# A change to a kernel

A Trainium2 kernel in raw Bass. Each change is traced through the code before it is run; then its result is given, and at the end why.

## The inputs

From the reference program:

~~~python
D_MODEL = 2048
BATCH = 1
SEQ = 256
DEPTH = 1
CHUNK = 64
N_MEM = 256
N_BRANCH = 3
D_CONV = D_MODEL // 2
CONV_WIDTH = 31
ATTN_HEAD_DIM = 64
D_ATTN = D_MODEL // 2
N_ATTN_HEADS = D_ATTN // ATTN_HEAD_DIM
LEFT_CHUNKS = 8
BAND = LEFT_CHUNKS + 1
MAX_REL = 256
N_MEM_HEADS = 4
D_MEM = D_MODEL // 2
MEM_HEAD_DIM = D_MEM // N_MEM_HEADS
D_FF = ((8 * D_MODEL // 3 + 255) // 256) * 256
FFN_CONV_WIDTH = 3
D_IN = 2 * D_CONV + 3 * D_ATTN + D_MEM + N_BRANCH * D_MODEL
SPLITS = (2 * D_CONV, 2 * D_CONV + 3 * D_ATTN, 2 * D_CONV + 3 * D_ATTN + D_MEM)
EPS = 1e-6
NEG_INF = -1e30
HEAD_DIM = 64
N_MIXERS = 4
HEADS_PER_MIXER = 8
GROUP_WIDTH = HEADS_PER_MIXER * HEAD_DIM
MIX_WIDTH = N_MIXERS * GROUP_WIDTH
N_HEADS_TOTAL = N_MIXERS * HEADS_PER_MIXER
SCALE = HEAD_DIM ** -0.5
REL_BUCKETS = 32
REL_MAX_DIST = 2048
DILATED_CONFIGS = ((128, 1), (512, 4), (2048, 16))
SWA_WINDOW = 128
SWA_KV_HEADS = 2
MOBA_BLOCK = 256
MOBA_TOPK = 3
NSA_KV_HEADS = 2
NSA_CMP_BLOCK = 32
def setup_inputs(seed=0):
    out = dict(first_inputs(seed))
    for name, value in second_inputs(seed + 1).items():
        if name != "x":
            out[name + "_2"] = value
    return out
def setup_inputs(seed=0):
    import zlib
    import numpy as np
    out = dict(_drawn_inputs(seed))
    spreads = {}
    factors = {'mem_norm_g': 7.987,
     'gate_b': 2.787,
     'conv_b': 2.804,
     'conv_ln_b': 5.496,
     'rel_bias': 4.691,
     'ffn_conv_b': 2.709,
     'norm1_g_2': 8.0,
     'norm2_g_2': 3.362,
     'nsa_pe_k_2': 8.0,
     'nsa_cmp_w1_k_2': 2.932,
     'nsa_cmp_w2_k_2': 2.779,
     'sinks_2': 64.0,
     'mix_norm_g_2': 8.0,
     'final_g_2': 7.968}
    for name, (base, spread) in spreads.items():
        noise = np.random.default_rng([zlib.crc32(name.encode()), seed]).standard_normal(out[name].shape)
        drawn = base * np.exp(spread * noise) if base else spread * noise
        out[name] = __import__('jax').numpy.asarray(drawn.astype(out[name].dtype))
    for name, factor in factors.items():
        out[name] = (out[name] * factor).astype(out[name].dtype)
    return out
~~~

## The kernel

This version passes the check below. Parts that the changes do not touch are left out, as marked.

~~~python
from contextlib import ExitStack, contextmanager
import numpy as np
import concourse.bass as bass
from concourse import mybir
F32 = mybir.dt.float32
F32R = mybir.dt.float32r
U32 = mybir.dt.uint32
ALU = mybir.AluOpType
ACT = mybir.ActivationFunctionType
AX = mybir.AxisListType
P = 128
S = 256
D = 2048
DC = D // P
# ... lines 15 to 21 left out
NE = 16
EPS = 1e-6
NEG = -1e30
NCMP = (S - 32) // 16 + 1
RAW = 4
SPL = 4
AHEAD = SPL - 1
# ... lines 29 to 44 left out
OWN = owners()
NT = len(OWN)
BASE = {}
_at = 0
for _name, _n, _ in PHASES:
    BASE[_name] = _at
# ... lines 51 to 92 left out
class Tile:
    def __init__(self, k, i=None, n=0, body=None):
        self.k, self.i, self.n, self.body = k, i, n, k if body is None else body
    def __add__(self, m):
        return Tile(self.k + m, self.i, self.n, self.body)
    def plus(self, value, slope):
        return value if self.i is None else value + slope * self.i
    def count(self):
        return self.plus(self.k + 1, self.n)
    def emptied(self, who):
        if self.i is None:
            return OWN[:max(self.k + 1, 0)].count(who)
        each = OWN[self.body:self.body + self.n].count(who)
        if each == 0:
            return OWN[:self.k + 1 + self.n].count(who)
        return OWN[:self.k + 1 + self.n].count(who) - each + each * self.i
# ... lines 109 to 170 left out
SECOND = second_tiles()
def second_slots():
    out, at = [], 0
    for kind, _, c in SECOND:
        out.append(at)
        at = at if (kind == "quad" and c < 3) or (kind == "three" and c < 2) else 1 - at
# ... lines 177 to 201 left out
NORMS = [("mem", 16), ("x", 16), ("lnmean", 8), ("lnvar", 8), ("ffn", 16), ("final", 16),
         ("norm1", 16), ("mixb", 4), ("mixd", 4), ("mixa", 4), ("mixc", 4), ("norm2", 16), ("final2", 16)]
NORM_AT = {n: k for k, (n, _) in enumerate(NORMS)}
FAST = ["ffn", "norm1", "norm2"]
# ... lines 206 to 209 left out
RUN = ["mem", "x", "ffn", "final", "norm2", "final2"]
GROUPS = {n: 3 if n in RUN else 0 if n in ("lnmean", "norm1") else k // 4 for n, k in NORMS}
SQ_AT, _at = {}, 0
for _name, _ in NORMS:
    SQ_AT[_name] = _at
    _at += GROUPS[_name]
ROOTS = ["mem", "x", "lnvar", "ffn", "norm1", "final", "mixb", "mixd", "mixa", "mixc", "norm2", "final2"]
ROOT_AT = {n: k for k, n in enumerate(ROOTS)}
# ... lines 218 to 222 left out
    _at += _n
def split_end(name):
# ... lines 225 to 230 stand in the diff
          cmpmask_d, tab_d, sinks_d, rbias_d, router_d, gd_d, w2_d, pe_d, grp_d, tri_d, out, fbias_d):
    with ExitStack() as ctx:
# ... lines 233 to 243 left out
        raw = sb("raw", [P, RAW, 2048])
        w_hi = sb("w_hi", [P, SPL, 2048], F32R)
        w_lo = sb("w_lo", [P, SPL, 2048], F32R)
# ... lines 247 to 251 left out
        ones = sb("ones", [P, P])
        ident = sb("ident", [P, P])
        small = sb("small", [P, 912])
        rstd = sb("rstd", [P, S])
        var = sb("var", [P, S])
        mod = sb("mod", [P, 96])
        scale1 = sb("scale1", [P, DC])
        scale2 = sb("scale2", [P, DC])
# ... lines 260 to 263 left out
        psT = ps("psT", [P, 2, 1024])
        psY = ps("psY", [P, 4, 512])
        psS = psY[:, 0:2, :]
        psP = psY[:, 2, :]
        psO = psY[:, 3, :]
        psN = psO[:, 0:S]
        psF = psY[:, 2, 0:S]
        psM = psO[:, S:2 * S]
        landed = [sem(f"tile_landed{s}") for s in range(RAW)]
        hi_done, lo_done, used = sem("tile_hi_done"), sem("tile_lo_done"), sem("tile_multiplied")
        emptied = {"A": sem("sums_emptied_act"), "D": sem("sums_emptied_dve")}
        L = {n: sem(f"loaded_{n}") for n in
             ("par", "par_mem", "mem0", "mem1", "mem2", "mem3", "x", "x_again", "ident", "tables", "sinks", "cmp", "gd", "router", "crow")}
        names = ["ones_set", "squares_ready", "sums_part", "variance_ready", "std_ready", "normed_ready",
                 "act_hi_ready", "act_lo_ready", "scores_ready", "max_ready", "exp_ready", "recip_ready",
                 "probs_ready", "probs_transposed", "probs_copied", "pv_ready", "head_out", "centered",
# ... lines 280 to 287 stand in the diff
                 "gate_lower", "gate_whole", "up_lower", "scattered", "scatter_added", "output_stored", "final_ready", "masks_set", "c_act",
                 "mean_sums", "lanes_added", "ffn_lower", "ffn_y", "gates_half", "lower_copied", "lower_pairs", "gated_product", "gate_done", "glu_done", "wo_added", "pool_step", "last_squares", "gain_squares", "gain_lanes",
                 "gain_last_squares", "gain_sums", "rstd_ready", "normed_pairs", "tail_chunk",
                 "carried", "pre_ready", "rstd_columns", "rstd_columns_copied", "conv_lane", "centred_lane", "first_hi", "first_lo"]
        W = {n: sem(n) for n in names}
# ... lines 293 to 301 left out
        def chunks(a, n):
            return pool[:, a:a + n, :]
        def flat(a, n):
            return pool[:, a:a + n, :].rearrange("p c s -> p (c s)")
        X, MEMX, KM, VM = 0, 16, 32, 40
        QM, Q, CV = 48, 56, 64
        K, V = 16, 24
        SQ = 64
# ... lines 310 to 313 left out
        H = 32
        ADA, CROW = (0, 8, 62), 52
        US, YS, HF = 20, 25, 48
# ... lines 317 to 329 stand in the diff
        def one(name, src, c):
# ... lines 331 to 340 left out
        zero = col(1)
# ... lines 342 to 345 left out
        aff = col(2 * NE)
        w8, m8, g8 = col(8), col(16), col(16)
        score, emask, picked = col(2 * NE), col(2 * NE), col(2 * NE)
        pair, gi2, one_hot, gid, best = col(8), col(2), col(8), col(4), col(4)
        cw, cw_big, cw_sum, in_group, rank8, rank, key = col(8), col(8), col(2), col(8), col(8), col(2), col(6)
        cs = col(12)
        rcol = col(2)
        iota = col(NE)
        warm_root = col(1)
# ... lines 355 to 447 left out
                    sp.dma_start(raw[:, t.k % RAW, :], tiles[group[s] * 48 + (BASE["moe"] + 12 * j + 4 * part + k)])\
# ... lines 449 to 463 left out
        def _(act):
# ... lines 465 to 524 left out
            def last_square(name, c, src, sq):
                if c == 0:
                    act.wait_ge(W["lanes_added"], 3 * RUN.index(name) + 2)
                nc.scalar.activation(pool[:, sq + 4 + c, :], pool[:, src + 12 + c, :], ACT.Square)\
                    .then_inc(W["last_squares"], 1)
            def gain_square(g, c):
# ... lines 531 to 534 left out
                if g == 3:
                    ins.then_inc(W["gain_last_squares"], 1)
# ... lines 537 to 549 stand in the diff
            def std(name):
                act.wait_ge(W["variance_ready"], NORM_AT[name] + 1)
                nc.scalar.activation(var[:, :], var[:, :], ACT.Sqrt).then_inc(W["std_ready"], 1)
            def hi(name, src, dst, bias=None, pre=None, part=None):
                for c in range(SPLIT_AT[name][1]) if part is None else part:
                    if pre:
                        act.wait_ge(W["normed_ready"], PRE_AT[pre] + c + 1)
                    nc.scalar.activation(a_hi[:, dst + c, :], one(name, src, c), ACT.Identity,
                                         bias=zero if bias is None else bias[:, c:c + 1])\
                        .then_inc(W["act_hi_ready"], 1)
            def attend(units, at, scratch, ticks=None):
                n = len(units)
                for u in range(n + 3) if ticks is None else ticks:
# ... lines 563 to 571 left out
                    if u < n:
                        unit, slot = units[u], (at + u) % 2
                        act.wait_ge(W["max_ready"], at + u + 1)
                        for qt in range(2):
# ... lines 576 to 581 left out
                            if unit["kind"] == "sink":
                                h = unit["head"]
                                last = nc.scalar.activation(esink[:, j:j + 1], nmx[:, j:j + 1], ACT.Exp,
                                                            bias=sinks[:, h:h + 1])
# ... lines 586 to 842 left out
            for n, (kind, dest, x) in enumerate(SECOND):
# ... lines 844 to 870 left out
                elif kind == "rows":
# ... lines 872 to 877 left out
                    else:
                        nc.scalar.activation(pool[:, dest, :], sums, ACT.Copy, scale=x).then_inc(emptied["A"], 1)
                elif kind == "quad" and x == 3:
                    token_sums(t + -3, SLOT2[n], dest)
                for m in "bdac":
# ... lines 883 to 891 stand in the diff
                    group_squares("norm2", g, H, SQ)
                for c in range(4 * g, 4 * g + 4):
                    if g == 3:
                        if c < 15:
                            act.wait_ge(W["tail_chunk"], 3 + c - 11)
                        else:
                            act.wait_ge(emptied["D"], OWN[:BASE["moe"]].count("D"))
# ... lines 899 to 911 stand in the diff
                                     psT[:, n % 4 // 2, 512 * (n % 2):512 * (n % 2) + 512], ACT.Copy)\
                    .then_inc(W["tokens_copied"], 1)
            t = Tile(BASE["moe"])
            wait(act, used, (t + -SPL).count())
            for p in range(4):
                if p < 3:
                    act.wait_ge(expert_piece[p], 16)
                else:
                    act.wait_ge(landed[t.k % RAW], 16 * (t.k // RAW + (t.k % RAW > 1)))
                nc.scalar.activation(w_hi[:, t.k % SPL, 512 * p:512 * p + 512], raw[:, t.k % RAW, 512 * p:512 * p + 512],
                                     ACT.Copy).then_inc(W["expert_hi"] if p < 3 else hi_done, 1)
            for k in range(1, AHEAD):
                split(Tile(BASE["moe"] + k))
            act.wait_ge(W["perms_turned"], 1)
            pairs = psS.rearrange("p a b -> p (a b)")
            nc.scalar.activation(pt_r[:, :, :].rearrange("p c s -> p (c s)"), pairs[:, 0:3 * S], ACT.Copy)
            nc.scalar.activation(cs, pairs[:, 3 * S:3 * S + 12], ACT.Copy).then_inc(W["perms_copied"], 1)
# ... lines 929 to 949 left out
            def expert_hi(e):
# ... lines 951 to 1052 left out
        def _(pe):
            def idle_products(n, into=None):
                for _ in range(n):
                    nc.tensor.matmul(psS[:, 1, 0:P] if into is None else into, ones[:, :], ones[:, :],
                                     start=True, stop=True)
# ... lines 1058 to 1067 left out
            def chunk_split(name, k):
                if name:
                    pe.wait_ge(W["act_lo_ready"], SPLIT_AT[name][0] + k + 1)
# ... lines 1071 to 1210 left out
            def run_sums(name, sq=SQ, lane=LANE, into=psN):
                run_lane(name, lane, into)
                for c in range(4):
                    run_last(name, c, sq, into)
# ... lines 1215 to 1347 left out
                    nc.tensor.matmul(psN, ones[:, :], pool[:, SQLN, :], start=True, stop=True).then_inc(W["sums_part"], 2)
# ... lines 1349 to 1425 left out
            def narrow(n, fresh=None, part=range(DC)):
                for k in part:
                    chunk_split(fresh, k)
                    wh, wl = hh[:, k * n:k * n + n], hl[:, k * n:k * n + n]
                    nc.tensor.matmul(psO[0:n, 0:S], wh, a_hi[:, k, :], start=k == 0, stop=False)
                    nc.tensor.matmul(psO[0:n, 0:S], wh, a_lo[:, k, :], start=False, stop=False)
                    last = nc.tensor.matmul(psO[0:n, 0:S], wl, a_hi[:, k, :], start=False, stop=k == DC - 1)
                return last
            def narrow_turned(n, src):
                for tt in range(2):
                    last = nc.tensor.transpose(psO[:, S + tt * n:S + tt * n + n], pool[0:n, src, tt * P:tt * P + P],
                                               ident[0:n, 0:n])
                return last
# ... lines 1439 to 1528 left out
            for n in range(len(SECOND)):
# ... lines 1530 to 1537 left out
                if n == 7:
                    pe.wait_ge(W["gd_lo"], 1)
                    pe.wait_ge(W["variance_ready"], NORM_AT["norm1"] + 1)
                    narrow(24).then_inc(W["gd_sums"], 1)
                if n == 9:
                    pe.wait_ge(W["gd_sigmoid"], 1)
                    narrow_turned(24, GSIG).then_inc(W["gd_turned"], 1)
                    pe.wait_ge(W["gd_ready"], 1)
                    pe.wait_ge(W["cmp_ready"], 2)
# ... lines 1547 to 1556 stand in the diff
                tt = n % 2
# ... lines 1558 to 1575 stand in the diff
                tri = flat(TRI, 1)[:, P:2 * P]
                nc.tensor.matmul(psP[:, 0:4], ones[:, :], one_hot[:, 0:4], start=True, stop=False)
                nc.tensor.matmul(psP[:, 0:4], ones[:, :], one_hot[:, 4:8], start=False, stop=True)
                nc.tensor.matmul(psP[:, 4:8], tri, one_hot[:, 0:4], start=True, stop=True)
# ... lines 1580 to 1602 stand in the diff
            def first_part(t):
                for i in range(4):
                    if i < 3:
                        pe.wait_ge(W["expert_lo"], i + 1)
                    else:
                        pe.wait_ge(lo_done, t.count())
# ... lines 1609 to 1729 left out
            def scatter_round(x, half):
                pe.wait_ge(W["rows_lo"], 4 * x + 4)
                for b in range(4):
                    if half:
                        pe.wait_ge(W["scatter_added"], 8 * x + b + 1)
                    for c in range(2):
                        ch = 8 * half + 2 * b + c
# ... lines 1737 to 1746 left out
            def gather(s, part):
# ... lines 1748 to 1750 left out
                for b in part:
# ... lines 1752 to 1754 left out
                    for c in range(4):
                        for tt in range(2):
                            last = nc.tensor.matmul(dst[:, P * c:P * c + n],
                                                    flat(XT + 8 * tt, 8)[:, P * (4 * b + c):P * (4 * b + c) + P],
                                                    pool[:, PERM + s - 1, tt * P:tt * P + n], start=tt == 0, stop=tt == 1)
                    last.then_inc(W["gathered"], 1)
            pe.wait_ge(W["tokens_copied"], 8)
            for stage, e in STAGES[:-1]:
                s, j = EXPERTS[e]
# ... lines 1764 to 1769 stand in the diff
                            scatter_round(SCATTERED_IN[e - 1], 1)
                elif stage == "up":
                    for k in range(4):
                        expert_part(e, 1, k)
                        if k == 1 and e == 0:
                            gather(3, range(4))
                        if k == 0 and e in SCATTERED_IN:
# ... lines 1777 to 1807 left out
        def _(dve):
            step = Tally(W["dve_step"])
            def link(ins):
                dve.wait_ge(step.sem, step.add(ins))
            def lo(t):
                if t.i is None and t.k >= NT:
                    return
                dve.wait_ge(hi_done, t.count())
                nc.vector.tensor_tensor(w_lo[:, t.k % SPL, :], raw[:, t.k % RAW, :],
                                        w_hi[:, t.k % SPL, :].bitcast(F32), ALU.subtract).then_inc(lo_done, 1)
# ... lines 1818 to 1825 left out
            def root(name, width, src=psN):
                m = NORM_AT[name]
                dve.wait_ge(W["sums_part"], SQ_AT[name] + GROUPS[name])
                nc.vector.tensor_scalar(var[:, :], src, 1.0 / width, EPS, ALU.mult, ALU.add)\
                    .then_inc(W["variance_ready"], 1)
                dve.wait_ge(W["std_ready"], m + (1 if m < NORM_AT["lnmean"] else 0))
                nc.vector.reciprocal(rstd[:, :], var[:, :]).then_inc(W["rstd_ready"], 1)
                dve.wait_ge(W["rstd_ready"], ROOT_AT[name] + 1)
# ... lines 1834 to 1843 left out
            def by_pairs(name, src, rows, bias=None):
                def scaled(p):
                    pair = chunks(src + 2 * p, 2)
                    nc.vector.tensor_tensor(pair, pair, rows.unsqueeze(1).to_broadcast([P, 2, S]), ALU.mult)\
                        .then_inc(W["normed_pairs"], 1)
                scaled(0)
                for p in range(8):
                    if p < 7:
                        scaled(p + 1)
                    if bias is not None:
                        act_lo(name, src, 0, bias=bias, part=range(2 * p, 2 * p + 2))
                        continue
                    dve.wait_ge(W["act_hi_ready"], SPLIT_AT[name][0] + 2 * p + 2)
                    nc.vector.tensor_tensor(a_lo[:, 2 * p:2 * p + 2, :], chunks(src + 2 * p, 2),
                                            a_hi[:, 2 * p:2 * p + 2, :].bitcast(F32), ALU.subtract)\
                        .then_inc(W["act_lo_ready"], 2)
# ... lines 1860 to 1863 left out
            def act_lo(name, src, dst, bias=None, part=None):
                for c in range(SPLIT_AT[name][1]) if part is None else part:
                    dve.wait_ge(W["act_hi_ready"], SPLIT_AT[name][0] + c + 1)
                    nc.vector.scalar_tensor_tensor(a_lo[:, dst + c, :], one(name, src, c),
                                                   zero if bias is None else bias[:, c:c + 1],
                                                   a_hi[:, dst + c, :].bitcast(F32), ALU.add, ALU.subtract)\
                        .then_inc(W["act_lo_ready"], 1)
# ... lines 1871 to 1957 left out
                    nc.vector.tensor_copy(pool[:, KM + k, :], psT[:, t.k % 2, 0:S]).then_inc(emptied["D"], 1)
# ... lines 1959 to 1999 left out
                nc.vector.scalar_tensor_tensor(dst, src, scale, dst, ALU.mult, ALU.add).then_inc(emptied["D"], 1)
# ... lines 2001 to 2031 left out
                nc.vector.tensor_tensor(glu, psT[:, t.k % 2, 0:S], glu, ALU.add).then_inc(emptied["D"], 1)
# ... lines 2033 to 2063 left out
                    nc.vector.tensor_tensor(gate, psT[:, t.k % 2, 0:S], gate, ALU.add).then_inc(emptied["D"], 1)
# ... lines 2065 to 2075 left out
                    nc.vector.tensor_tensor(whole, halves[:, :, 0, :], whole, ALU.add).then_inc(emptied["D"], 1)
# ... lines 2077 to 2088 left out
            nc.vector.tensor_scalar(rstd[:, :], psN, 1.0 / HALF, None, ALU.mult).then_inc(W["variance_ready"], 1)
# ... lines 2090 to 2114 left out
                    nc.vector.tensor_tensor(h, psT[:, t.k % 2, 0:S], h, ALU.add).then_inc(emptied["D"], 1)
# ... lines 2116 to 2140 left out
                nc.vector.tensor_tensor(u, psT[:, (t + k).k % 2, 0:S], u, ALU.add).then_inc(emptied["D"], 1)
# ... lines 2142 to 2155 left out
                nc.vector.tensor_tensor(a, psT[:, (t + k).k % 2, :], a, ALU.add).then_inc(emptied["D"], 1)
# ... lines 2157 to 2280 left out
                nc.vector.tensor_copy(c_x, psT[0:2 * NCMP, SLOT2[n], 0:P]).then_inc(emptied["D"], 1)
# ... lines 2282 to 2284 left out
                nc.vector.tensor_tensor(c_u, c_u, c_x, ALU.mult).then_inc(W["cmp_gelu"], 1)
# ... lines 2286 to 2288 left out
                nc.vector.tensor_scalar(c_g, c_g, 0.5, None, ALU.mult).then_inc(W["cmp_gelu"], 1)
            def gelu_copied(r):
                dve.wait_ge(W["cmp_gelu_turned"], r + 1)
                nc.vector.tensor_copy(c_gt, psP[:, P:P + 2 * NCMP]).then_inc(W["cmp_gelu_copied"], 1)
            def cmp_ready(r):
# ... lines 2294 to 2304 left out
            def mix_variance(m):
                name = "mix" + m
                dve.wait_ge(W["sums_part"], SQ_AT[name] + 1)
                nc.vector.tensor_scalar(var[:, :], psM, 2.0 / HALF, EPS, ALU.mult, ALU.add)\
                    .then_inc(W["variance_ready"], 1)
            def mix_normed(m):
                name, q = "mix" + m, Q2 + MIX_Q[m]
                dve.wait_ge(W["std_ready"], NORM_AT[name])
                nc.vector.reciprocal(rstd[:, :], var[:, :]).then_inc(W["rstd_ready"], 1)
                dve.wait_ge(W["rstd_ready"], ROOT_AT[name] + 1)
                normed(name, q, q, pc("mix2_g", MIX_Q[m], 4))
            def mix_lo(m):
                name, q = "mix" + m, Q2 + MIX_Q[m]
                for c in range(4):
                    dve.wait_ge(W["act_hi_ready"], SPLIT_AT[name][0] + c + 1)
                    hi_c, lo_c = (h_hi[:, c, :], h_lo[:, c, :]) if m == "b" else \
# ... lines 2321 to 2326 stand in the diff
                    if n == MIX_STEP[m] + 1:
                        mix_variance(m)
                if t.k + AHEAD < BASE["moe"]:
# ... lines 2330 to 2336 left out
                if n == 11:
                    dve.wait_ge(W["std_ready"], NORM_AT["norm1"])
                    nc.vector.reciprocal(rstd[:, :], var[:, :]).then_inc(W["rstd_ready"], 1)
                    dve.wait_ge(W["rstd_ready"], ROOT_AT["final"] + 1)
# ... lines 2341 to 2344 left out
                if kind == "out":
                    dve.wait_ge(used, t.count())
                    dve.wait_ge(W["carried"], 16)
                    for c in range(4 * x, 4 * x + 4):
                        h = pool[:, H + c, :]
                        ins = nc.vector.scalar_tensor_tensor(h, psT[:, SLOT2[n], c % 4 * S:c % 4 * S + S],
                                                             mod[:, 32 + c:33 + c], h, ALU.mult, ALU.add)
# ... lines 2352 to 2357 stand in the diff
                    dve.wait_ge(emptied["A"], OWN[:BASE["two"] + 2].count("A"))
                    cmp_in(1)
                elif n == 3:
# ... lines 2361 to 2374 left out
                elif n == 9:
                    dve.wait_ge(W["gd_turned"], 1)
                    nc.vector.tensor_copy(gd, psO[:, S:S + 48]).then_inc(W["gd_ready"], 1)
# ... lines 2378 to 2397 stand in the diff
                link(ins)
# ... lines 2399 to 2412 left out
            nc.vector.tensor_tensor(by_tile(one_hot), per_row(iota[:, 0:4], 4), per_tile(gi2, 4), ALU.is_equal)\
# ... lines 2414 to 2425 stand in the diff
            nc.vector.reduce_sum(rank, by_tile(rank8), AX.X)
            link(nc.vector.tensor_scalar(emask, emask, -NEG, NEG, ALU.mult, ALU.add))
            nc.vector.scalar_tensor_tensor(key.rearrange("p (s t) -> p s t", t=2), rank.unsqueeze(1).to_broadcast([P, 3, 2]),
# ... lines 2429 to 2436 left out
            link(nc.vector.tensor_tensor(picked, picked, aff, ALU.mult))
            link(nc.vector.reduce_sum(by_tile(cw), picked.rearrange("p (t g e) -> p t e g", t=2, e=4), AX.X))
            link(nc.vector.reduce_sum(cw_sum, by_tile(cw), AX.X))
# ... lines 2440 to 2445 stand in the diff
                    numbers = flat(TRI, 1)[:, 0:P]
                    if s == 2:
                        slots = slots.rearrange("p (h t) -> p h t", h=2)
# ... lines 2449 to 2465 stand in the diff
            def gate_rows(e):
# ... lines 2467 to 2492 left out
            def expert_lo(e):
# ... lines 2494 to 2618 left out
        def _(pl):
# ... lines 2620 to 2629 left out
            def link(ins):
                pl.wait_ge(step.sem, step.add(ins))
# ... lines 2632 to 2641 left out
                pl.wait_ge(W[sem], (3 * RUN.index(LANES[sem]) if sem == "lanes_added" else 0) + g)
# ... lines 2643 to 2690 left out
            pl.dma_start(flat(28, 1)[:, P:P + 64], w2_d[1]).then_inc(L["cmp"], 16)
            for j in range(2):
                pl.dma_start(flat(29, 1)[64 * j:64 * j + 64, 0:64], pe_d).then_inc(L["cmp"], 16)
            LANES["lanes_added"] = "final"
            for g in range(3):
                pl.wait_ge(W["squares_ready"], SQ_AT["final"] + g + 1)
                lane_group(g, US, FINAL_LANE, "lanes_added")
                if g < 2:
                    pl.wait_ge(W["gain_squares"], g + 1)
                    lane_group(g, GAIN_SQ, GAIN_LANE, "gain_lanes")
            attend(SECOND_UNITS, 20, SC2)
            pl.wait_ge(W["head_out"], 52)
            pl.dma_start(flat(RRAW, 1)[:, 0:256], router_d).then_inc(L["router"], 16)
# ... lines 2704 to 2709 stand in the diff
          "tab", "sinks", "rbias", "router", "gd", "w2", "pe", "grp", "tri"]
def bucket(dist):
# ... lines 2712 to 2767 left out
    part = [two[:, o[n]:o[n + 1]] for n in range(17)]
# ... lines 2769 to 2829 left out
~~~

## The check

Each version is built for the chip and then run in the instruction-level simulator with its race detector on. The run must end, and the outputs must be finite and agree with the reference within bounds. A version can fail by a data race, a semaphore race, a deadlock, NaN or inf, wrong values, a read of memory that it has not written, or a refusal by the build. The simulator fills memory that was never written with NaN and refuses most reads of bytes that still belong to an earlier tile.

## Change 1, to the kernel above

~~~diff
--- before.py
+++ after.py
@@ -225,6 +225,7 @@
     return sum(SPLIT_AT[name])
 ADA_FIRST = 6
 ADA_EACH = 9
+POOLED = 4
 def ada_place(k):
     return None if k % 4 == 3 else k - k // 4
 def build(nc, tiles, ada_tiles, x_d, mem_d, params_d, crow_d, rel_rev, onehot_d, maskrow_d, ident_d,
@@ -280,8 +281,8 @@
                  "conv_in", "conv_done", "dve_step", "merged_ready", "taps_done",
                  "silu_done", "pairs_read", "hidden_hi", "hidden_lo", "last_hidden_hi", "last_hidden_lo", "ada_done", "bias_rows", "bias_rows_copied",
                  "bias_rows_stored", "gd_hi", "gd_lo", "gd_sums", "gd_sigmoid", "gd_turned", "gd_ready", "cmp_in", "cmp_hi", "cmp_lo",
-                 "cmp_gelu", "cmp_tanh", "cmp_gelu_turned", "cmp_gelu_copied", "cmp_out", "cmp_ready", "cv_silu", "router_hi",
-                 "router_lo", "router_sums", "router_sigmoid", "router_turned", "one_hot", "group_counts", "group_ids", "ident_r_set",
+                 "cmp_gelu", "cmp_tanh", "cmp_gelu_turned", "cmp_gelu_copied", "cmp_out", "cmp_ready", "cv_silu", "router_ready",
+                 "router_sums", "logits_scaled", "router_sigmoid", "rstd_rows", "rstd_copied", "pairs_pooled", "one_hot", "group_counts", "group_ids", "ident_r_set",
                  "tokens_turned", "tokens_copied", "perms_ready", "perms_turned", "perms_copied",
                  "expert_hi", "expert_lo", "gathered", "window_hi", "window_lo", "expert_silu", "expert_hidden",
                  "expert_turned", "expert_down", "group_out", "group_added", "rows_hi", "rows_lo",
@@ -317,13 +318,17 @@
         LANE, GAIN_SQ, FINAL_LANE, GAIN_LANE = 72, 62, 70, 71
         VAR2, RSTD2 = 16, 17
         PRE = 0
-        KP, SQM, GSIG, RSIG = 30, 24, 62, 63
+        KP, SQM, GSIG = 30, 24, 62
         GELU = 64
         SC1, SC2 = (0, 8, 12), (60, 28, 68)
         ROWS = 72
         ES, YS2, PERM, TRI = 52, 60, 68, 74
         XT = 0
-        GDRAW, RRAW = 60, 60
+        GDRAW, RRAW, RDIAG, RSHIFT = 60, 60, 62, 63
+        router_rows = flat(RRAW + 1, 1)
+        shift_part, shift_row = flat(RSHIFT, 1)[:, 0:NE], flat(RSHIFT, 1)[:, NE:2 * NE]
+        router_var = flat(RSHIFT, 1)[:, 2 * NE:2 * NE + 2]
+        psL, psC, psR = psM[:, 0:2 * NE], psM[:, 2 * NE:2 * NE + 2], psM[:, 64:64 + NE]
         slots = flat(CV, 11)[:, 0:(HC + 1) * (S + PAD)].rearrange("p (c s) -> p c s", c=HC + 1)
         hp = slots[:, 1:HC + 1, :]
         cv = slots[:, 0:HC, 0:S]
@@ -537,13 +542,16 @@
                 elif c == 3:
                     ins.then_inc(W["gain_squares"], 1)
             def pair_waits(name, c):
-                act.wait_ge(W["normed_pairs"], 8 * FAST.index(name) + c // 2 + 1)
+                if name == "norm2" and c // 2 >= POOLED:
+                    act.wait_ge(W["pairs_pooled"], c // 2 - POOLED + 1)
+                else:
+                    act.wait_ge(W["normed_pairs"], 8 * FAST.index(name) + c // 2 + 1)
             def hi_pairs(name, src):
                 for c in range(0, DC, 2):
                     pair_waits(name, c)
                     nc.scalar.activation(a_hi[:, c:c + 2, :], chunks(src + c, 2), ACT.Copy).then_inc(W["act_hi_ready"], 2)
-            def hi_shifted(name, src, bias):
-                for c in range(DC):
+            def hi_shifted(name, src, bias, part=range(DC)):
+                for c in part:
                     pair_waits(name, c)
                     nc.scalar.activation(a_hi[:, c, :], pool[:, src + c, :], ACT.Identity, bias=bias[:, c:c + 1])\
                         .then_inc(W["act_hi_ready"], 1)
@@ -883,9 +891,6 @@
                     if n == MIX_STEP[m]:
                         mix_squares(m)
                 attend(SECOND_UNITS, 20, SC2, ticks_at(n, 1, N_UNITS + 3))
-            act.wait_ge(L["router"], 32)
-            act.wait_ge(used, BASE["moe"] - 12)
-            nc.scalar.activation(hflat[:, 0:256], flat(RRAW, 1)[:, 0:256], ACT.Copy).then_inc(W["router_hi"], 1)
             for g in range(4):
                 if g < 3:
                     act.wait_ge(emptied["D"], OWN[:BASE["moe"] - 3 + g].count("D"))
@@ -899,13 +904,17 @@
                         last_square("norm2", c - 12, H, SQ)
                     nc.scalar.activation(pool[:, PRE + c, :], pool[:, H + c, :], ACT.Identity, bias=zero,
                                          scale=scale2[:, c:c + 1]).then_inc(W["pre_ready"], 1)
-            std("norm2")
+            act.wait_ge(W["variance_ready"], NORM_AT["norm2"] + 1)
+            nc.scalar.activation(rcol, router_var, ACT.Sqrt).then_inc(W["std_ready"], 1)
+            act.wait_ge(W["rstd_rows"], 1)
+            nc.scalar.activation(rstd[:, :], psP[:, 0:S], ACT.Copy).then_inc(W["rstd_copied"], 1)
             act.wait_ge(used, BASE["moe"])
+            nc.scalar.activation(warm_root, zero, ACT.Sigmoid)
             nc.scalar.activation(ident_r[:, :], ident[:, :], ACT.Copy).then_inc(W["ident_r_set"], 1)
-            nc.scalar.activation(warm_root, zero, ACT.Sigmoid)
-            hi_shifted("norm2", PRE, mod[:, 48:64])
-            act.wait_ge(W["router_sums"], 1)
-            nc.scalar.activation(pool[0:NE, RSIG, :], psO[0:NE, 0:S], ACT.Sigmoid).then_inc(W["router_sigmoid"], 1)
+            hi_shifted("norm2", PRE, mod[:, 48:64], range(4))
+            act.wait_ge(W["logits_scaled"], 1)
+            nc.scalar.activation(aff, aff, ACT.Sigmoid).then_inc(W["router_sigmoid"], 1)
+            hi_shifted("norm2", PRE, mod[:, 48:64], range(4, DC))
             for n in range(8):
                 act.wait_ge(W["tokens_turned"], n + 1)
                 nc.scalar.activation(flat(XT + 8 * (n % 2) + 2 * (n // 2), 2),
@@ -1547,10 +1556,39 @@
                 for m in "bdac":
                     if n == MIX_STEP[m]:
                         mix_sums(m)
-            run_sums("norm2")
-            idle_products(20)
-            pe.wait_ge(W["router_lo"], 1)
-            pe.wait_ge(W["variance_ready"], NORM_AT["norm2"] + 1)
+            def logits(part):
+                for c in part:
+                    if c < 12:
+                        pe.wait_ge(emptied["D"], OWN[:BASE["moe"] - 3 + c // 4].count("D"))
+                    elif c < 15:
+                        pe.wait_ge(W["tail_chunk"], 3 + c - 11)
+                    else:
+                        pe.wait_ge(emptied["D"], OWN[:BASE["moe"]].count("D"))
+                    for tt in range(2):
+                        last = nc.tensor.matmul(psL[:, NE * tt:NE * tt + NE], pool[:, H + c, tt * P:tt * P + P],
+                                                router_rows[:, NE * c:NE * c + NE], start=False, stop=c == DC - 1)
+                return last
+            def column_sums(src, end):
+                for tt in range(2):
+                    last = nc.tensor.matmul(psC[:, tt:tt + 1], pool[:, src, tt * P:tt * P + P], ones[:, 0:1],
+                                            start=False, stop=end)
+                return last
+            pe.wait_ge(W["router_ready"], 1)
+            pe.wait_ge(W["variance_ready"], NORM_AT["norm2"])
+            nc.tensor.matmul(psR, ones[:, :], shift_part, start=True, stop=False).then_inc(W["router_sums"], 1)
+            logits(range(2))
+            pe.wait_ge(W["lanes_added"], 3 * RUN.index("norm2") + 3)
+            column_sums(LANE, False)
+            for c in range(4):
+                pe.wait_ge(W["last_squares"], 4 * RUN.index("norm2") + c + 1)
+                last = column_sums(SQ + 4 + c, c == 3)
+                if c < 3:
+                    logits([2 + c])
+            last.then_inc(W["sums_part"], 3)
+            logits(range(5, 8))
+            pe.wait_ge(W["rstd_ready"], ROOT_AT["norm2"] + 1)
+            nc.tensor.matmul(psP[:, 0:S], ones[:, :], flat(RDIAG, 1), start=True, stop=True).then_inc(W["rstd_rows"], 1)
+            logits(range(8, DC)).then_inc(W["router_sums"], 1)
             pe.wait_ge(W["ident_r_set"], 1)
             def turned_tokens(n):
                 wait(pe, W["tokens_copied"], n - 3)
@@ -1558,18 +1596,12 @@
                 for c in range(4):
                     dst = psT[:, n % 4 // 2, 512 * (n % 2) + P * c:512 * (n % 2) + P * c + P]
                     ch = 4 * (n // 2) + c
+                    chunk_split("norm2", ch)
                     nc.tensor.matmul(dst, a_hi[:, ch, tt * P:tt * P + P], ident_r[:, :], start=True, stop=False)
                     last = nc.tensor.matmul(dst, a_lo[:, ch, tt * P:tt * P + P], ident_r[:, :], start=False, stop=True)
                 last.then_inc(W["tokens_turned"], 1)
-            for b in range(4):
-                last = narrow(NE, "norm2", range(4 * b, 4 * b + 4))
-                if b == 3:
-                    last.then_inc(W["router_sums"], 1)
-                else:
-                    for n in range(2 * b, min(2 * b + 2, 4)):
-                        turned_tokens(n)
-            pe.wait_ge(W["router_sigmoid"], 1)
-            narrow_turned(NE, RSIG).then_inc(W["router_turned"], 1)
+            for n in range(2):
+                turned_tokens(n)
             def group_counts():
                 pe.wait_ge(W["one_hot"], 1)
                 pe.wait_ge(L["router"], 32)
@@ -1580,23 +1612,23 @@
                 nc.tensor.matmul(psP[:, 8:12], ones[:, :], one_hot[:, 0:4], start=True, stop=False)
                 nc.tensor.matmul(psP[:, 8:12], tri, one_hot[:, 4:8], start=False, stop=True)\
                     .then_inc(W["group_counts"], 1)
-            for n in range(4, 6):
-                turned_tokens(n)
             group_counts()
-            for n in range(6, 8):
+            for n in range(2, 8):
                 turned_tokens(n)
             idle_products(10)
-            pe.wait_ge(W["perms_ready"], 1)
-            pairs = psS.rearrange("p a b -> p (a b)")
-            for s in range(3):
-                for tt in range(2):
-                    nc.tensor.transpose(pairs[:, s * S + tt * P:s * S + tt * P + P],
-                                        pool[:, PERM + s, tt * P:tt * P + P], ident[:, :])
-            for s in range(3):
-                for tt in range(2):
-                    last = nc.tensor.matmul(pairs[:, 3 * S + 4 * s:3 * S + 4 * s + 4], pool[:, PERM + s, tt * P:tt * P + P],
-                                            cw[:, 4 * tt:4 * tt + 4], start=tt == 0, stop=tt == 1)
-            last.then_inc(W["perms_turned"], 1)
+            def turned_perms():
+                pe.wait_ge(W["perms_ready"], 1)
+                pairs = psS.rearrange("p a b -> p (a b)")
+                for s in range(3):
+                    for tt in range(2):
+                        nc.tensor.transpose(pairs[:, s * S + tt * P:s * S + tt * P + P],
+                                            pool[:, PERM + s, tt * P:tt * P + P], ident[:, :])
+                for s in range(3):
+                    for tt in range(2):
+                        last = nc.tensor.matmul(pairs[:, 3 * S + 4 * s:3 * S + 4 * s + 4],
+                                                pool[:, PERM + s, tt * P:tt * P + P],
+                                                cw[:, 4 * tt:4 * tt + 4], start=tt == 0, stop=tt == 1)
+                last.then_inc(W["perms_turned"], 1)
             def weights(t, at, n):
                 slot = t.k % SPL
                 return w_hi[:, slot, at:at + n], w_lo[:, slot, at:at + n]
@@ -1764,6 +1796,8 @@
                 if stage == "gate":
                     for k in range(4):
                         expert_part(e, 0, k)
+                        if k == 1 and e == 0:
+                            turned_perms()
                         if k == 1 and e and e - 1 not in DRAINED:
                             turn(e - 1)
                         if k == 1 and e - 1 in SCATTERED_IN:
@@ -2321,6 +2355,15 @@
                         (a_hi[:, 4 * "dac".index(m) + c, :], a_lo[:, 4 * "dac".index(m) + c, :])
                     nc.vector.tensor_tensor(lo_c, pool[:, q + c, :], hi_c.bitcast(F32), ALU.subtract)\
                         .then_inc(W["act_lo_ready"], 1)
+            def router_parts():
+                dve.wait_ge(L["router"], 32)
+                raw_rows = flat(RRAW, 1).rearrange("p (c e) -> p c e", e=NE)
+                nc.vector.tensor_tensor(router_rows.rearrange("p (c e) -> p c e", e=NE), raw_rows,
+                                        scale2[:, :].unsqueeze(2).to_broadcast([P, DC, NE]), ALU.mult)
+                link(nc.vector.tensor_tensor(flat(RDIAG, 1).rearrange("p (c e) -> p c e", e=NE), raw_rows,
+                                             mod[:, 48:64].unsqueeze(2).to_broadcast([P, DC, NE]), ALU.mult))
+                nc.vector.reduce_sum(shift_part, flat(RDIAG, 1).rearrange("p (c e) -> p e c", e=NE), AX.X)\
+                    .then_inc(W["router_ready"], 1)
             for n, (kind, what, x) in enumerate(SECOND):
                 t = Tile(BASE["two"] + n)
                 for m in "bdac":
@@ -2352,6 +2395,8 @@
                         if n == len(SECOND) - 1 and c < 15:
                             ins.then_inc(W["tail_chunk"], 1)
                     ins.then_inc(emptied["D"], 1)
+                if n == len(SECOND) - 2:
+                    router_parts()
                 if n == 0:
                     cmp_lo(0)
                 elif n == 1:
@@ -2378,20 +2423,53 @@
                     dve.wait_ge(L["sinks"], 16 * SMALL_LOADS)
                     dve.wait_ge(W["gd_ready"], 1)
                 attend(SECOND_UNITS, 20, SC2, Q2, ticks_at(n, 1, N_UNITS + 4))
-            dve.wait_ge(W["router_hi"], 1)
-            nc.vector.tensor_tensor(hl[:, 0:256], flat(RRAW, 1)[:, 0:256], hh[:, 0:256], ALU.subtract)\
-                .then_inc(W["router_lo"], 1)
-            root("norm2", D)
+            dve.wait_ge(W["router_sums"], 1)
+            nc.vector.tensor_copy(shift_row, psR)
+            dve.wait_ge(W["sums_part"], SQ_AT["norm2"] + GROUPS["norm2"])
+            nc.vector.tensor_scalar(router_var, psC, 1.0 / D, EPS, ALU.mult, ALU.add).then_inc(W["variance_ready"], 1)
+            dve.wait_ge(W["std_ready"], NORM_AT["norm2"])
+            link(nc.vector.reciprocal(rcol, rcol))
+            nc.vector.tensor_tensor(flat(RDIAG, 1).rearrange("p (t n) -> p t n", t=2),
+                                    ident[:, :].unsqueeze(1).to_broadcast([P, 2, P]),
+                                    rcol.unsqueeze(2).to_broadcast([P, 2, P]), ALU.mult).then_inc(W["rstd_ready"], 1)
+            dve.wait_ge(W["rstd_copied"], 1)
             dve.wait_ge(W["pre_ready"], 32)
-            by_pairs("norm2", PRE, rstd[:, :], bias=mod[:, 48:64])
-            dve.wait_ge(W["router_turned"], 1)
-            link(nc.vector.tensor_copy(aff, psO[:, S:S + 2 * NE]))
+            rows = rstd[:, :]
+            def pair_scaled(p):
+                pair = chunks(PRE + 2 * p, 2)
+                nc.vector.tensor_tensor(pair, pair, rows.unsqueeze(1).to_broadcast([P, 2, S]), ALU.mult)\
+                    .then_inc(W["normed_pairs"], 1)
+            def pair_lo(p):
+                act_lo("norm2", PRE, 0, bias=mod[:, 48:64], part=range(2 * p, 2 * p + 2))
+            pair_scaled(0)
+            pair_scaled(1)
+            pair_lo(0)
+            pair_scaled(2)
+            pair_lo(1)
+            dve.wait_ge(W["router_sums"], 2)
+            for tt in range(2):
+                ins = nc.vector.scalar_tensor_tensor(aff[:, NE * tt:NE * tt + NE], psL[:, NE * tt:NE * tt + NE],
+                                                     rcol[:, tt:tt + 1], shift_row, ALU.mult, ALU.add)
+            ins.then_inc(W["logits_scaled"], 1)
+            pair_scaled(3)
+            dve.wait_ge(W["router_sigmoid"], 1)
             def by_tile(x):
                 return x.rearrange("p (t n) -> p t n", t=2)
             def per_tile(x, n):
                 return x.unsqueeze(2).to_broadcast([P, 2, n])
             def per_row(x, n):
                 return x.unsqueeze(1).to_broadcast([P, 2, n])
+            def first_tile():
+                t = Tile(BASE["moe"])
+                for p in range(4):
+                    if p < 3:
+                        dve.wait_ge(W["expert_hi"], p + 1)
+                    else:
+                        dve.wait_ge(hi_done, t.count())
+                    at = 512 * p
+                    nc.vector.tensor_tensor(w_lo[:, t.k % SPL, at:at + 512], raw[:, t.k % RAW, at:at + 512],
+                                            w_hi[:, t.k % SPL, at:at + 512].bitcast(F32), ALU.subtract)\
+                        .then_inc(W["expert_lo"] if p < 3 else lo_done, 1)
             def ranked(src):
                 for tt in range(2):
                     ins = nc.vector.max(m8[:, 8 * tt:8 * tt + 8], src[:, tt, :])
@@ -2414,12 +2492,16 @@
                 .then_inc(W["one_hot"], 1)
             link(nc.vector.tensor_tensor(by_tile(emask), per_row(grp, NE), per_tile(gi2, NE), ALU.is_equal))
             link(nc.vector.tensor_tensor(score, score, emask, ALU.mult))
+            pair_lo(2)
             dve.wait_ge(W["group_counts"], 1)
             link(nc.vector.scalar_tensor_tensor(w8[:, 0:4], psP[:, 0:4], 4.0, iota[:, 0:4], ALU.mult, ALU.subtract))
             link(nc.vector.max(m8[:, 0:8], w8))
             nc.vector.max_index(idx_big[:, :], m8[:, 0:8], w8).then_inc(W["group_ids"], 1)
             dve.wait_ge(W["group_ids"], 1)
             link(nc.vector.tensor_copy(gid, idx_big[:, 0:4]))
+            for p in range(3, 8):
+                pair_lo(p)
+            first_tile()
             nc.vector.tensor_tensor(rank8, psP[:, 4:12], one_hot, ALU.mult)
             link(nc.vector.tensor_tensor(in_group.rearrange("p (s t) -> p s t", t=2), gid.unsqueeze(2).to_broadcast([P, 4, 2]),
                                          gi2.unsqueeze(1).to_broadcast([P, 4, 2]), ALU.is_equal))
@@ -2440,6 +2522,7 @@
             link(nc.vector.reciprocal(cw_sum, cw_sum))
             link(nc.vector.tensor_tensor(by_tile(cw), by_tile(cw), per_tile(cw_sum, 4), ALU.mult))
             nc.vector.tensor_tensor(by_tile(cw_big), by_tile(cw), per_tile(in_group[:, 0:2], 4), ALU.mult)
+            lo(Tile(BASE["moe"] + 1))
             for s in range(3):
                 for tt in range(2):
                     slots = pool[:, PERM + s, tt * P:tt * P + P]
@@ -2449,17 +2532,7 @@
                         numbers = flat(TRI, 1)[:, 0:HT].unsqueeze(1).to_broadcast([P, 2, HT])
                     ins = nc.vector.tensor_scalar(slots, numbers, key[:, 2 * s + tt:2 * s + tt + 1], None, ALU.is_equal)
             ins.then_inc(W["perms_ready"], 1)
-            t = Tile(BASE["moe"])
-            for p in range(4):
-                if p < 3:
-                    dve.wait_ge(W["expert_hi"], p + 1)
-                else:
-                    dve.wait_ge(hi_done, t.count())
-                at = 512 * p
-                nc.vector.tensor_tensor(w_lo[:, t.k % SPL, at:at + 512], raw[:, t.k % RAW, at:at + 512],
-                                        w_hi[:, t.k % SPL, at:at + 512].bitcast(F32), ALU.subtract)\
-                    .then_inc(W["expert_lo"] if p < 3 else lo_done, 1)
-            for k in range(1, AHEAD):
+            for k in range(2, AHEAD):
                 lo(Tile(BASE["moe"] + k))
             def half_of(j):
                 return slice(512 * (j % 2), 512 * (j % 2) + 512)
@@ -2704,6 +2777,12 @@
             pl.dma_start(flat(TRI, 1), tri_d).then_inc(L["router"], 16)
             pl.wait_ge(L["router"], 32)
             lanes("norm2", SQ, LANE)
+            pl.wait_ge(W["rstd_copied"], 1)
+            pl.wait_ge(W["pre_ready"], 32)
+            for p in range(POOLED, 8):
+                pair = chunks(PRE + 2 * p, 2)
+                nc.gpsimd.tensor_tensor(pair, pair, rstd[:, :].unsqueeze(1).to_broadcast([P, 2, S]), ALU.mult)\
+                    .then_inc(W["pairs_pooled"], 1)
             lanes("final2", HF, 56)
 SMALL_LOADS = 6
 INPUTS = ["tiles", "ada_tiles", "x", "mem", "params", "crow", "rel_rev", "onehot", "maskrow", "ident", "cmpmask",
~~~

### Trace

1. The diff in order.
 - Names: `POOLED = 4`. Semaphores `router_hi`, `router_lo`, `router_turned` go; `router_ready`, `logits_scaled`, `rstd_rows`, `rstd_copied`, `pairs_pooled` come.
 - Buffers: `RDIAG` is pool chunk 62, `RSHIFT` 63, `router_rows` 61. `psL`, `psC`, `psR` are columns of `psM`, all inside `psO`, one 2 KiB bank.
 - ACT: `pair_waits` splits between `normed_pairs` and `pairs_pooled`; `hi_shifted` takes a part. The root acts on `rcol`; a copy of `psP` fills `rstd`. The sigmoid works on `aff`, between hi chunks 0-3 and 4-15.
 - PE: logits from raw `H`, column sums in `psC`, broadcast of the root through `RDIAG`. `turned_tokens` waits by `chunk_split`; the permutation turn moves into expert 0.
 - DVE: `router_parts`, the root in columns, `pair_scaled` and `pair_lo` spread among the ranking, first weight tiles moved earlier.
 - Pool: scales pairs 4-7 in place.

2. Router inputs. `router_parts` runs at `n == len(SECOND) - 2` after `dve.wait_ge(L["router"], 32)`. Pool sends the router load after `head_out` 52, so the scratch at chunk 60 onward is finished. Could DVE wait on heads that it has yet to make? The last output products follow mixer c, which needs every head (`head_out` 52), so the heads precede these last steps. `router_rows` and `shift_part` are written before `router_ready`. DVE's reduce reads `RDIAG` behind a `link`. This closes.

3. Accumulation bits. `psR` uses `start=True` and clears the bank's bits; `psL` and `psC` then use `start=False`, so their first write overwrites and later ones add. The Trainium skill's PSUM page describes exactly this for disjoint columns after one clearing matmul. No later matmul in this stretch clears bank 3; `psP` is the bank before it. Before `psR`, PE waits `variance_ready` at `NORM_AT["norm2"]` = 11, so the last mixer variance has been read. The values are sound.

4. Bank sharing in time. After `psR`, PE issues `logits(range(2))` into the same bank while DVE, released by `router_sums` 1, runs `nc.vector.tensor_copy(shift_row, psR)`. Nothing holds the logits back: their waits name only earlier output sums. Likewise DVE reads `psC` after `sums_part` while PE goes on with `logits(range(5, 8))` into `psL`. Is that harmless because the columns differ? The PSUM page says that a TensorE write and a VectorE read of one bank and quadrant collide even at disjoint columns. These outputs cover all 128 partitions. So a bank conflict is possible here.

5. Counts. `sums_part` gets 3, as `GROUPS["norm2"]` = 3 needs. `std_ready` reaches 11, since `lnmean` has none. `variance_ready` reaches 12. `rstd_ready` reaches `ROOT_AT["norm2"] + 1` = 11. `lanes_added` is 3*4+3 = 15 and `last_squares` 16+c+1. `normed_pairs` for norm2 goes 17 to 20, for pairs 0-3; chunks 8-15 use `pairs_pooled` 1 to 4. All agree.

6. The root. `RDIAG[p,t,n] = ident[p,n] * rcol[p,t]`; ones times it gives the root of token n on every partition. ACT copies `psP[:, 0:S]` and raises `rstd_copied`. `group_counts` rewrites `psP` only after `one_hot`, which DVE raises after passing `rstd_copied`. Pool reads `rstd` and PRE after `rstd_copied` and `pre_ready` 32, touches SBUF only, and its pairs are disjoint from DVE's. This closes.

7. Possible cycle. DVE issues pairs 0 and 1, then `pair_lo(0)`, pair 2 and `pair_lo(1)`; ACT supplies hi chunks 0-3 and waits `logits_scaled`. PE finishes its logits before `ident_r_set`, so `router_sums` 2 arrives and DVE raises `logits_scaled`. After the sigmoid ACT does hi chunks 4-15. PE turns tokens 0 and 1, needing only lo chunks 0-3, then waits `one_hot`. DVE raises it, does `pair_lo(2)`, and gets `group_counts`. No cycle appears.

8. Token copies against PRE. The buffers are `PRE = 0` and `XT = 0`, so chunks 0-15 serve both. ACT's copy n writes `flat(XT + 8 * (n % 2) + 2 * (n // 2), 2)`:
 - n=0 writes chunks 0,1; n=1 writes 8,9;
 - n=2 writes 2,3; n=3 writes 10,11;
 - n=7 writes 14,15.
 
 The readers of PRE are ACT's own hi chunks, all earlier in its queue, and DVE's `act_lo("norm2", PRE, 0, ...)`. Does anything hold copy n=1 until `pair_lo(4)` has read chunks 8 and 9?

9. Following that question. Copy n=1 waits `tokens_turned` 2. PE's `turned_tokens(1)` has tt = 1 and ch = 0..3, so its `chunk_split` asks at most for lo chunk 3, that is `pair_lo(1)`. Turned tokens 0 and 1 need neither `one_hot` nor any later lo. ACT has only its hi chunks 4-15 before this copy. Those need `normed_pairs` 20 and `pairs_pooled` 4, and neither tells that a lo was read. DVE reaches `for p in range(3, 8): pair_lo(p)` only after the ranking, `one_hot`, `pair_lo(2)`, `group_counts` and `group_ids`. The lo side's only wait is `act_hi_ready`, which ACT raised before the copy. So the ACT write to chunks 8,9 and the DVE read of them are unordered in both directions.

10. Checking the rest of that hazard. Copy n=0 writes chunks 0,1 after lo chunks 0-3, ordered. Copy n=2 is ordered by lo chunks up to 7. Copy n=3 needs `tokens_turned` 4, hence lo chunks up to 7, yet writes chunks 10,11, read by `pair_lo(5)`: also unordered. Copies n=5 and 7 write 12,13 and 14,15 after lo chunks up to 11 and 15; n=5 is unordered against `pair_lo(6)`, n=7 is covered.
 Was this covered before? The old ACT waited `router_sums`, raised by the last `narrow`, whose `chunk_split` waited on all 16 lo chunks. That wait went with the removed block, and the new `logits_scaled` carries no such meaning.

11. Remaining places. `turned_perms` in expert 0 writes `psS` after `perms_ready`. ACT's wait on `perms_turned` follows its expert splits `range(1, AHEAD)`, which are tiles 1 and 2. DVE has `first_tile()`, then `lo` of tile 1, then perms, then tile 2. PE's first expert parts need those lo tiles; the parts before k=1 rest partly on omitted lines, so nothing further is claimed there.

12. Weighing. The missing order between ACT's token copy into chunks 8,9 and DVE's `pair_lo(4)` read follows from printed waits on every schedule. If the copy lands first, `a_lo` is also wrong, but the unordered accesses themselves come first. The bank-3 overlap of step 4 is a second fault of the same class. The forecast is a data race, reported on pool chunks 8-13 or earlier on the `psO` bank.

Verdict before the run: it fails with a data race (chance of passing: 4 in 100).

### Result

The version failed with a data race.

~~~text
PsumBankConflict: PSUM bank conflict (core 0): DVE READ(psY) and the earlier PE WRITE(psY) both use PSUM bank 7, partitions 0-31, and nothing orders them: the earlier instruction is PE instruction #13005 and engine DVE is only synchronized with PE instructions through #13001.
Prior Instruction I-14307 :  PE Matmult out=[dt.float32@psY_set+1808:[[2048, 128], [1, 16]]] in=[dt.float32@pool_set+15632:[[19200, 128], [1, 16]], dt.float32@pool_set+8576:[[19200, 128], [1, 128]]] start_tensor_calc=False stop_tensor_calc=False tile_size=(128, 128) tile_position=(0, 0) 
Current Instruction I-21728 : DVE TensorCopy wait:S[router_sums]>=1 out=[dt.float32@pool_set+16144:[[19200, 128], [1, 16]]] in=[dt.float32@psY_set+1856:[[2048, 128], [1, 16]]] 
~~~

## Trying a fix

Step 4 found this fault. PE #13005 writes `psL` at psY_set+1808, DVE's TensorCopy reads `psR` at +1856, both in bank 7, and DVE follows PE only through #13001. The read of `psC` has the same gap. Steps 9 and 10 give the unordered token copies over PRE, which are mended too.

~~~diff
--- before.py
+++ after.py
@@ -918,4 +918,5 @@
             for n in range(8):
                 act.wait_ge(W["tokens_turned"], n + 1)
+                act.wait_ge(W["act_lo_ready"], SPLIT_AT["norm2"][0] + 8 * (n % 2) + 2 * (n // 2) + 2)
                 nc.scalar.activation(flat(XT + 8 * (n % 2) + 2 * (n // 2), 2),
                                      psT[:, n % 4 // 2, 512 * (n % 2):512 * (n % 2) + 512], ACT.Copy)\
@@ -1586,4 +1587,5 @@
                     logits([2 + c])
             last.then_inc(W["sums_part"], 3)
+            pe.wait_ge(W["variance_ready"], NORM_AT["norm2"] + 1)
             logits(range(5, 8))
             pe.wait_ge(W["rstd_ready"], ROOT_AT["norm2"] + 1)
@@ -2425,6 +2427,6 @@
                 attend(SECOND_UNITS, 20, SC2, Q2, ticks_at(n, 1, N_UNITS + 4))
             dve.wait_ge(W["router_sums"], 1)
+            dve.wait_ge(W["sums_part"], SQ_AT["norm2"] + GROUPS["norm2"])
             nc.vector.tensor_copy(shift_row, psR)
-            dve.wait_ge(W["sums_part"], SQ_AT["norm2"] + GROUPS["norm2"])
             nc.vector.tensor_scalar(router_var, psC, 1.0 / D, EPS, ALU.mult, ALU.add).then_inc(W["variance_ready"], 1)
             dve.wait_ge(W["std_ready"], NORM_AT["norm2"])
~~~

DVE now reads `psR` and `psC` after the last column sum, and PE writes bank 7 again only after `variance_ready` 12. Each token copy waits for the lo pair that reads its two chunks. No cycle is seen: `group_counts` precedes the turns from 2 on, and DVE's lo part needs no token copy. The main risk is a further fault in the earlier first expert parts, whose sums rest on omitted lines. Chance of passing: 77 in 100.

The patched version stopped with an error in the simulator.

~~~text
RuntimeError: I-14339: start=False matmul into psY outside an open accumulation group in that PSUM bank (none started, already stopped, or the data belongs to another group): missing start=True?
~~~

### A second try, on top of the first

The bank conflict no longer shows; the run now reaches a fault that it hid. Message I-14339 refuses a `start=False` product in a bank without an open group. Against I-14307, the logits product of chunk 1, tt = 1, it lies 32 numbers later. Sixteen products follow up to the last column sum, tt = 1, with waits between them, so that sum is the likely one. `stop=end` had closed the group at tt = 0. `stop=c == DC - 1` repeats the slip in `logits`, and chunks 5 to 15 would also follow a closed group. A repair must stop once, at tt = 1, and open a new group for chunks 5 to 15. As `start=True` clears the bank's bits, these need their own columns, added on DVE. This also avoids reading an open group.

~~~diff
--- before.py
+++ after.py
@@ -330,4 +330,5 @@
         router_var = flat(RSHIFT, 1)[:, 2 * NE:2 * NE + 2]
         psL, psC, psR = psM[:, 0:2 * NE], psM[:, 2 * NE:2 * NE + 2], psM[:, 64:64 + NE]
+        psL2 = psM[:, 96:96 + 2 * NE]
         slots = flat(CV, 11)[:, 0:(HC + 1) * (S + PAD)].rearrange("p (c s) -> p c s", c=HC + 1)
         hp = slots[:, 1:HC + 1, :]
@@ -1567,11 +1568,13 @@
                         pe.wait_ge(emptied["D"], OWN[:BASE["moe"]].count("D"))
                     for tt in range(2):
-                        last = nc.tensor.matmul(psL[:, NE * tt:NE * tt + NE], pool[:, H + c, tt * P:tt * P + P],
-                                                router_rows[:, NE * c:NE * c + NE], start=False, stop=c == DC - 1)
+                        sums = psL if c < 5 else psL2
+                        last = nc.tensor.matmul(sums[:, NE * tt:NE * tt + NE], pool[:, H + c, tt * P:tt * P + P],
+                                                router_rows[:, NE * c:NE * c + NE],
+                                                start=c == 5 and tt == 0, stop=c == DC - 1 and tt == 1)
                 return last
             def column_sums(src, end):
                 for tt in range(2):
                     last = nc.tensor.matmul(psC[:, tt:tt + 1], pool[:, src, tt * P:tt * P + P], ones[:, 0:1],
-                                            start=False, stop=end)
+                                            start=False, stop=end and tt == 1)
                 return last
             pe.wait_ge(W["router_ready"], 1)
@@ -2453,4 +2456,9 @@
                 ins = nc.vector.scalar_tensor_tensor(aff[:, NE * tt:NE * tt + NE], psL[:, NE * tt:NE * tt + NE],
                                                      rcol[:, tt:tt + 1], shift_row, ALU.mult, ALU.add)
+            link(ins)
+            for tt in range(2):
+                ins = nc.vector.scalar_tensor_tensor(aff[:, NE * tt:NE * tt + NE], psL2[:, NE * tt:NE * tt + NE],
+                                                     rcol[:, tt:tt + 1], aff[:, NE * tt:NE * tt + NE],
+                                                     ALU.mult, ALU.add)
             ins.then_inc(W["logits_scaled"], 1)
             pair_scaled(3)
~~~

Bank 7 now holds two groups in turn: `psR`, `psL` and `psC` end at the last column sum, and `psL2` runs from chunk 5 to 15. The new start clears bits only, so the first sums stay readable, and `variance_ready` 12 keeps DVE's reads before it. The `link` orders the two additions into `aff`. Columns 96 to 127 of `psM` are free of the other sums. What is left is a fault further on, in token turns, the ranking or the first expert. Chance of passing: 72 in 100.

The patched version passed the check.

The pass confirms that the bank-7 overlap is gone and that the accumulation groups are accepted; the patched version was not run on a chip. The patch cures the fault. It gives up the overlap of `logits(range(5, 8))` with DVE's `psC` read. The order for the token copies was not tested alone. "A repair must stop once, at tt = 1, and open a new group" overstates it: it is the repair tried here. What omitted lines do in the first expert parts was left as a risk, not asserted.

## Why change 1 failed

The Trainium skill's PSUM page decides the case: a TensorE write and a VectorE read of one bank and quadrant collide even at disjoint columns. It says that this raises `PSUM_COLLISION` and mostly gives the reader wrong data, so a chip can give wrong values when the two overlap. Before the change ACT read the router's sums after `router_sums`, and DVE read the turned values after `router_turned`. Each was raised by PE's last product into that bank before the read, and the turning products waited for `router_sigmoid`.

The second fault is one of group flags. Here the simulator refuses a `start=False` product in a bank whose group has been stopped. In this kernel the first product of a group in a bank and quadrant has to start it, and the stop belongs on its very last product, across all columns there. The same page says that `last_mm` has no observable effect on trn2, so a misplaced stop by itself changes no value on a chip. The second try therefore meets a rule of the simulator, while the waits of the first try remove the collision that a chip would meet. A new start clears bits over the whole bank but keeps the data, which is why `psL` stays readable beside `psL2`.

The trace in hindsight. Step 4 decided it: it names the very pair, the `shift_row` copy against `logits(range(2))`. The counts of step 5 recompute correctly.

Step 3 holds for the written-bits, but its "The values are sound" did not look at the stops: `stop=end` ends the bank's group at tt = 0 of the last column sum, and more `start=False` products follow. The second run stopped on that rule.

Step 8 is false in "The readers of PRE are ACT's own hi chunks, all earlier in its queue, and DVE's `act_lo`": DVE's `pair_scaled` and Pool's scaling also read it, in place, though ACT's hi waits order both. Step 9 is too wide in "neither tells that a lo was read": DVE raises `normed_pairs` 20 at `pair_scaled(3)`, after `pair_lo(0)` and `pair_lo(1)`, but that says nothing of `pair_lo(4)`.

The fault of steps 9 and 10 stands in the printed code: copies 1, 3 and 5 against `pair_lo` 4, 5 and 6. No run reported it, since the first stopped elsewhere and both patches carry its cure, a wait on `act_lo_ready` before each copy. Step 11 partly rested on left-out lines.

To carry over. When a change packs several small matmul results into one PSUM bank, check for each VectorE or ScalarE access that every matmul into that bank and quadrant is ordered before or after it, since disjoint columns do not separate them; then check that each group in the bank starts once and stops only at its last matmul.
